# A change to a kernel

A Trainium2 kernel in raw Bass. Each change is traced through the code before it is run; then its result is given, and at the end why.

## The inputs

From the reference program:

~~~python
D_MODEL = 1024
BATCH = 1
SEQ = 256
DEPTH = 2
GRID_W = 64
CTX_LEN = 256
N_MIXERS = 2
N_POOL_LAYERS = (DEPTH + 1) // 2
N_DELTA_LAYERS = DEPTH // 2
NORM_EPS = 1e-6
POOL_WINDOWS = (2, 4, 8, 16)
N_POOL_GROUPS = 4
POOL_GROUP = D_MODEL // N_POOL_GROUPS
DN_HEADS = 8
DN_HEAD_DIM = D_MODEL // DN_HEADS
DN_CONV = 5
DN_CHUNK = 64
PEER_HEADS = 8
PEER_KEY_DIM = 256
PEER_N_KEYS = 128
PEER_N_EXPERTS = PEER_N_KEYS ** 2
PEER_TOPK = 16
PEER_BLOCK = 128
kernel_name = "hybrid_pool_deltanet_peer_dit"
_drawn_inputs = setup_inputs
def setup_inputs(seed: int = 0) -> dict:
    key = jax.random.key(seed)
    ks = jax.random.split(key, 24)
    D = D_MODEL
    f32 = jnp.float32
    nrm = lambda k, shape, s: jax.random.normal(k, shape, f32) * s
    dt = jnp.exp(jax.random.uniform(ks[13], (N_DELTA_LAYERS, 2, DN_HEADS), f32,
                                    minval=float(np.log(1e-3)), maxval=float(np.log(1e-1))))
    return {
        "x": nrm(ks[0], (BATCH, SEQ, D), 1.0),
        "c": nrm(ks[1], (BATCH, D), 1.0),
        "ctx": nrm(ks[2], (BATCH, CTX_LEN, D), 1.0),
        "c_ctx": nrm(ks[3], (D,), 1.0),
        "mod_w": nrm(ks[4], (DEPTH, D, 6 * D), 0.5 * D ** -0.5),
        "mod_b": nrm(ks[5], (DEPTH, 6 * D), 0.02),
        "norm1_g": 1.0 + nrm(ks[6], (DEPTH, D), 0.02),
        "norm2_g": 1.0 + nrm(ks[7], (DEPTH, D), 0.02),
        "pool_w": nrm(ks[8], (N_POOL_LAYERS, N_POOL_GROUPS, POOL_GROUP, POOL_GROUP), POOL_GROUP ** -0.5),
        "pool_scale": 1.0 + nrm(ks[9], (N_POOL_LAYERS, D), 0.1),
        "dn_w_in": nrm(ks[10], (N_DELTA_LAYERS, D, 4 * D + 4 * DN_HEADS), D ** -0.5),
        "dn_conv_w": nrm(ks[11], (N_DELTA_LAYERS, DN_CONV, 3 * D), DN_CONV ** -0.5),
        "dn_a_log": jnp.log(jax.random.uniform(ks[12], (N_DELTA_LAYERS, 2, DN_HEADS), f32, minval=1.0, maxval=16.0)),
        "dn_dt_bias": dt + jnp.log(-jnp.expm1(-dt)),
        "dn_norm_g": 1.0 + nrm(ks[14], (N_DELTA_LAYERS, DN_HEAD_DIM), 0.02),
        "dn_w_out": nrm(ks[15], (N_DELTA_LAYERS, D, D), D ** -0.5),
        "peer_wq": nrm(ks[16], (DEPTH, D, PEER_HEADS * PEER_KEY_DIM), D ** -0.5),
        "peer_keys": nrm(ks[17], (DEPTH, PEER_HEADS, 2, PEER_N_KEYS, PEER_KEY_DIM // 2), (PEER_KEY_DIM // 2) ** -0.5),
        "peer_u": nrm(ks[18], (DEPTH, PEER_N_EXPERTS, D), D ** -0.5),
        "peer_v": nrm(ks[19], (DEPTH, PEER_N_EXPERTS, D), 0.5),
        "final_g": 1.0 + nrm(ks[20], (D,), 0.02),
    }
def setup_inputs(seed=0):
    import zlib
    import numpy as np
    out = dict(_drawn_inputs(seed))
    spreads = {}
    factors = {'ctx': 3.055,
     'c_ctx': 4.378,
     'norm1_g': 4.146,
     'norm2_g': 3.287,
     'dn_norm_g': 8.0,
     'final_g': 2.952}
    for name, (base, spread) in spreads.items():
        noise = np.random.default_rng([zlib.crc32(name.encode()), seed]).standard_normal(out[name].shape)
        drawn = base * np.exp(spread * noise) if base else spread * noise
        out[name] = __import__('jax').numpy.asarray(drawn.astype(out[name].dtype))
    for name, factor in factors.items():
        out[name] = (out[name] * factor).astype(out[name].dtype)
    return out
~~~

## The kernel

This version passes the check below. Parts that the changes do not touch are left out, as marked.

~~~python
from contextlib import ExitStack
import numpy as np
import concourse.bass as bass
import concourse.mybir as mybir
F32 = mybir.dt.float32
F32R = mybir.dt.float32r
BF16 = mybir.dt.bfloat16
U32 = mybir.dt.uint32
ACT = mybir.ActivationFunctionType
ALU = mybir.AluOpType
AX = mybir.AxisListType
P = 128
D = 1024
NC = D // P
T = 256
DEPTH = 2
GRID_W = 64
ROWS = T // GRID_W
EPS = 1e-6
WINDOWS = (2, 4, 8, 16)
HEADS = 8
TOPK = 16
NKEYS = 128
NT = T // P
NQ = 2 * HEADS
NE = NKEYS
NMOD = 6 * NC
MOD_RING = 8
GRP = 512
N_GRP = 6 * D // GRP
NIN = 4 * NC
OCTET, QUAD = 8, 4
N_OCT = T // OCTET
ACT_GATED = 3
RING = 4
AHEAD = 2
L0 = NQ + 2 * NE
W_IN = L0
W_OUT = L0 + NIN
L1 = L0 + NIN + NC
NBLOCKS = L1 + L0
RECTS = [(0, 1), (1, 2), (2, 4), (4, 8), (8, 16)]
RECTS = [(lo, hi, TOPK // (lo + 1)) for lo, hi in RECTS]
PAIRS = [n for lo, hi, n in RECTS for a in range(lo, hi)]
PAIRS[8:] = [1] * 8
OFF = [sum(PAIRS[:a]) for a in range(TOPK)]
NCAND = sum(PAIRS)
TAIL = 8
def build(nc, a, out):
    ctx = ExitStack()
    with ctx:
        def sb(name, shape, dt=F32):
            return ctx.enter_context(nc.sbuf_tensor(name, shape, dt))
        def sem(name):
            return ctx.enter_context(nc.semaphore(name))
        buf = sb("buf", [P, NE, T])
        h_hi = sb("h_hi", [P, NC, T], F32R)
        h_lo = sb("h_lo", [P, NC, T], F32R)
        raw_all = sb("raw", [P, RING, NC, P])
        raw = [raw_all[:, i] for i in range(RING)]
        hi = [sb(f"hi{i}", [P, NC, P], F32R) for i in range(RING)]
        lo = [sb(f"lo{i}", [P, NC, P], F32R) for i in range(RING)]
        mods = sb("mods", [P, DEPTH, NMOD, 2])
        ident = sb("ident", [P, P])
        iota = sb("iota", [P, P])
        eps = sb("eps", [P, 1])
        pmark = sb("pmark", [P, 1])
        table = sb("table", [P, 16])
        gated1 = sb("gated1", [P, 16, P])
        iota_b = sb("iota_b", [P, P], BF16)
        one = sb("one", [P, 1])
        eps_q = sb("eps_q", [P, 1])
        fin_g2 = sb("fin_g2", [P, NC])
# ... lines 74 to 77 left out
        def region(block, shape, dt=F32):
            n = int(np.prod(shape))
            if dt == BF16:
                n //= 2
            v = flat[:, block * T:block * T + n]
            if dt != F32:
                v = v.bitcast(dt)
            names = "abc"[:len(shape)]
            if len(shape) > 1:
                v = v.rearrange(f"p ({' '.join(names)}) -> p {' '.join(names)}",
                                **{c: s for c, s in zip(names[1:], shape[1:])})
            return v
        def at(off, *shape):
            v = flat[:, off:off + int(np.prod(shape))]
            if len(shape) > 1:
                names = "abc"[:len(shape)]
                v = v.rearrange(f"p ({' '.join(names)}) -> p {' '.join(names)}",
                                **{c: s for c, s in zip(names[1:], shape[1:])})
            return v
# ... lines 97 to 123 left out
        WT1, X, BE, E, ET, K_t, KG0, V_t, WT0, U0 = work
        o_acc = region(40, (HEADS, T))
        WT = [WT0, WT1]
        U_t = [U0, at(19456, HEADS, P)]
        KG = [KG0, gated1[:, 0:HEADS, :]]
        QG = [at(13312, HEADS, P), gated1[:, HEADS:, :]]
        AE = [[at(12288 + 512 * q, 4, P) for q in range(2)],
              [g4[q][:, :, :].rearrange("p b t -> p (b t)").rearrange("p (a b) -> p a b", a=4) for q in range(2)]]
        BODIES = [(i // 4, (i // 2) % 2 if i % 2 == 0 else 1 - (i // 2) % 2, i % 2) for i in range(8)]
        M_CUM, M_CHUNK, M_SEG, M_STRICT, M_INCL, M_LEV = 0, 2, 3, 5, 7, 9
# ... lines 134 to 137 left out
        qT = region(96, (NQ, T))
        sc = region(112, (2 * HEADS, 2, NKEYS))
        pY = ctx.enter_context(nc.psum_tensor("pY", [P, 4, 512], F32))
        pS_pair = ctx.enter_context(nc.psum_tensor("pS", [P, 2, 512], F32))
        pG_pair = ctx.enter_context(nc.psum_tensor("pG", [P, 2, 512], F32))
        pS = [pS_pair[:, i] for i in range(2)]
# ... lines 144 to 148 left out
        lo_ready = sem("lo_ready")
        block_done = sem("block_done")
        evacuated = sem("evacuated")
# ... lines 152 to 177 left out
        picksT = sem("picksT")
        e_masked = sem("e_masked")
        e_first = sem("e_first")
        parts_ready = sem("parts_ready")
        first_ready = sem("first_ready")
        rows_gated = sem("rows_gated")
        onehot = sem("onehot")
        gates_mm = sem("gates_mm")
        gated = sem("gated")
        w_hi = sem("w_hi")
        w_lo = sem("w_lo")
        res_in = sem("res_in")
        h_in = sem("h_in")
        out_done = sem("out_done")
        fin_ready = sem("fin_ready")
        def halves(v, *shape):
            names = "abcd"[:len(shape)]
            return v.bitcast(BF16).rearrange(f"p ({' '.join(names)}) -> p {' '.join(names)}", **dict(zip(names[1:], shape[1:])))
        raw_flat = raw_all[:, :, :, :].rearrange("p r c e -> p (r c e)")
        hots = [halves(gated1[:, :, :].rearrange("p a b -> p (a b)"), 4, OCTET, P),
                halves(raw_flat[:, 2 * D:4 * D], 4, OCTET, P)]
        first_rows = halves(raw_flat[:, 0:D], 2, OCTET, P)
        pairs = halves(raw_flat[:, D:2 * D], 4, T, 2)
        i1p, i2p = pairs[:, 0], pairs[:, 1]
        g_pairs = [pairs[:, 2], pairs[:, 3], halves(gT[:, :], T, 2)]
        bank_pair = [pG_pair, pS_pair]
        def mod_slot(j):
            if j < RING:
                return raw[j][:, :, :].rearrange("p c e -> p (c e)").rearrange("p (c e) -> p c e", c=2)
            return region(44 + 4 * j, (2, GRP))
        picks = [g4[i // 2][:, :, :].rearrange("p b t -> p (b t)")[:, (i % 2) * T:(i % 2 + 1) * T] for i in range(3)]
        g_left = g4[1][:, :, :].rearrange("p b t -> p (b t)")[:, T:2 * T]
        U_ROUTE = RING * 2 * HEADS
        NEG = -3.0e38
# ... lines 212 to 241 left out
        e0 = sem("e0")
# ... lines 243 to 259 left out
        KD = 2 * L0
        NKV = 2 * HEADS
# ... lines 262 to 264 left out
        class Chain:
            def __init__(self, eng, s):
                self.eng, self.s, self.n, self.base = eng, s, 0, None
            def loop(self, i, per):
                self.base, self.i, self.per, self.start = self.n, i, per, self.n
            def end(self, trips):
                assert self.n - self.base == self.per, (self.n - self.base, self.per)
                self.n, self.base = self.base + self.per * trips, None
            def link(self, ins):
                self.mark(ins)
                self.wait()
            def mark(self, ins):
                self.n += 1
                ins.then_inc(self.s, 1)
            def wait(self):
                self.eng.wait_ge(self.s, self.n if self.base is None else self.i * self.per + self.n)
        @block.sync
        def _(sp):
            for dst, src in ((small[:, 0:2 * NC], a["cT"]), (ident[:, :], a["ident"]),
                             (small[:, 16:16 + DEPTH * NMOD], a["mod_bT"]),
                             (small[:, 112:112 + 2 * DEPTH * NC], a["gainT"]),
                             (small[:, 144:144 + NC], a["pool_scaleT"])):
                sp.dma_start(dst, src).then_inc(consts_in, 16)
            def adaln_weights(n0, n1):
                with sp.Fori(0, n1 - n0) as n:
                    for j in range(MOD_RING):
                        sp.wait_ge(mod_done, MOD_RING * n + (MOD_RING * n0 + j + 1))
                        sp.dma_start(mod_slot(j), a["mod_wT"][bass.ds(MOD_RING * n + (MOD_RING * n0 + j), 1)]
                                     .rearrange("o p c e -> p (o c) e")).then_inc(mod_in[j], 16)
            adaln_weights(0, 3)
            for dst, src in ((res[0], a["xT"]), (res[1], a["ctxT"]), (counts, a["counts"]), (pool_w, a["pool_wT"])):
                sp.dma_start(dst, src).then_inc(tokens_in, 16)
            adaln_weights(3, DEPTH * N_GRP * RING // MOD_RING)
            def stream(k0, d0, n_blocks):
                with sp.Fori(0, n_blocks // RING) as n:
                    for j in range(RING):
                        sp.wait_ge(lo_ready, RING * n + (k0 + j + 1))
                        sp.dma_start(raw[j][:, :, :], a["blocks"][bass.ds(RING * n + (d0 + j), 1)]
                                     .rearrange("o p c e -> p (o c) e")).then_inc(raw_in[j], 16)
            def stream_peer(g, k0, d0):
                stream(k0, d0, NQ + NE)
                for j in range(RING):
                    if j == AHEAD:
                        sp.wait_ge(gates_mm, N_OCT * (g + 1))
                    sp.wait_ge(lo_ready, k0 + NQ + NE + j + 1)
                    sp.dma_start(raw[j][:, :, :], a["blocks"][d0 + NQ + NE + j]).then_inc(raw_in[j], 16)
                stream(k0 + NQ + NE + RING, d0 + NQ + NE + RING, NE - RING)
            sp.wait_ge(mod_done, MOD_RING + DEPTH * RING * N_GRP)
# ... lines 313 to 319 left out
        def _(act):
            s = nc.scalar
            tables = [0]
            def preload(func):
                s.activation(table[:, tables[0]:tables[0] + 1], eps[:, :], func)
                tables[0] += 1
# ... lines 326 to 328 left out
            def norm(k, x, wait):
                wait()
                s.activation(sq, x, ACT.Square).then_inc(squares, 1)
                act.wait_ge(mean_sq, k + 1)
                if k:
                    act.wait_ge(normed, k)
                s.activation(std, pG[0][:, 0:T], ACT.Sqrt, bias=eps[:, :]).then_inc(std_ready, 1)
            def split_hi(n, k0, j):
                k = RING * n + (k0 + j) if n is not None else k0 + j
                slot = (k0 + j) % RING
                rounds = (k0 + j) // RING + 1
                act.wait_ge(raw_in[slot], (n + rounds) * 16 if n is not None else 16 * rounds)
                act.wait_ge(block_done, k + 1)
                s.copy(hi[slot][:, :, :], raw[slot][:, :, :]).then_inc(hi_ready, 1)
            def h_high(n_normed):
                act.wait_ge(normed, n_normed)
                s.copy(h_hi[:, :, :], nrm).then_inc(h_hi_ready, 1)
            def peer(g, k0, e0, last):
                preload(ACT.Gelu)
                with act.Fori(0, NQ // RING) as n:
                    for j in range(RING):
                        split_hi(n, k0, j + AHEAD)
                        act.wait_ge(block_done, RING * n + (k0 + j + 1 + RING))
                        s.copy(qT[:, bass.ds(RING * n + j, 1), :], pS[j % 2][:, 0:T].unsqueeze(1)).then_inc(evacuated, 1)
                def u_blocks(b0, nb):
                    with act.Fori(0, nb // RING) as n:
                        for j in range(RING):
                            split_hi(n, k0 + NQ + b0, j + AHEAD)
                            act.wait_ge(block_done, RING * n + (k0 + NQ + b0 + j + 1 + RING))
                            s.activation(buf[:, bass.ds(RING * n + (b0 + j), 1), :], pS[j % 2][:, 0:T].unsqueeze(1), ACT.Gelu).then_inc(evacuated, 1)
                act.wait_ge(spilled, (48, 64, 80)[g])
                u_blocks(0, U_ROUTE)
                act.wait_ge(exp_in, g + 1)
                s.activation(top[0], top[0], ACT.Exp).then_inc(exp_done, 1)
                preload(ACT.Gelu)
                u_blocks(U_ROUTE, NE - U_ROUTE)
                def gate_rows(n, o):
                    act.wait_ge(first_ready, 2 * n + (N_OCT * g + o + 1) if n is not None else N_OCT * g + o + 1)
                    for t in range(OCTET - ACT_GATED, OCTET):
                        tok = 16 * n + (8 * o + t) if n is not None else 8 * o + t
                        for q in range(3):
                            i = s.activation(hots[o % 2][:, 1 + q, t, :], first_rows[:, o % 2, t, :], ACT.Copy, scale=picks[q][:, bass.ds(tok, 1)])
                    i.then_inc(rows_gated, 1)
                act.wait_ge(parts_ready, g + 1)
                with act.Fori(0, N_OCT // 2) as n:
                    for o in range(2):
                        gate_rows(n, o)
                kv = k0 + NQ + NE
                act.wait_ge(gated, N_OCT * (g + 1))
                def v_body(n, b0, peel):
                    for j in range(RING):
                        b = RING * n + (b0 + j) if n is not None else b0 + j
                        act.wait_ge(block_done, b + (kv + 1))
                        s.copy(w_h(j), buf[:, bass.ds(b, 1), :] if n is not None else buf[:, b:b + 1, :]).then_inc(w_hi, 1)
                        if not (peel and j + AHEAD >= RING):
                            split_hi(n, kv + b0, j + AHEAD)
                nl = NE // RING - (1 if last else 0)
                with act.Fori(0, nl) as n:
                    v_body(n, 0, False)
                if last:
                    v_body(None, NE - RING, True)
            def w_h(j):
                return h_hi[:, j:j + 1, :]
            def init():
                for j in range(AHEAD):
                    split_hi(None, 0, j)
            def adaln(L, g0, groups):
                with act.Fori(0, groups // 2) as n:
                    for i in range(2):
                        m = 2 * n + (L * N_GRP + g0 + i)
                        act.wait_ge(mod_done, m * RING + RING + MOD_RING)
                        s.copy(row[i], pS[i][0:2, :]).then_inc(row_ready, 1)
            adaln(0, 0, N_GRP)
            act.wait_ge(tokens_in, 16 * 4)
# ... lines 403 to 409 left out
            act.wait_ge(h_in, 16)
            s.copy(h_hi[:, :, :], hn).then_inc(h_hi_ready, 1)
            peer(1, L0, NQ + NE, False)
            def s_evac(k0, e0, nb, f):
                with act.Fori(0, nb // RING) as n:
                    for j in range(RING):
                        split_hi(n, k0, j + AHEAD)
                        act.wait_ge(block_done, RING * n + (k0 + j + 1 + RING))
                        f(n, j)
            def to_pads(c0):
                def f(n, j):
                    act.wait_ge(conv_done, RING * n + (c0 + j + 1))
                    s.copy(pads[j][:, 2:2 + T], pS[j % 2][:, 0:T]).then_inc(evacuated, 1)
                return f
            def to_z(n, j):
                s.activation(zs[:, bass.ds(RING * n + j, 1), :], pS[j % 2][:, 0:T].unsqueeze(1), ACT.Silu).then_inc(evacuated, 1)
            norm(4, res[1], lambda: act.wait_ge(c_in, 16))
            h_high(5)
# ... lines 428 to 453 left out
            def prepare(i, ph, tile, d):
# ... lines 455 to 458 left out
                s.copy(K_t, pyf[:, 0:HEADS, :])
                s.copy(V_t, pyf[:, HEADS:, :]).then_inc(kv_sb, 1)
                act.wait_ge(be1, i + 1)
                for h in range(HEADS):
# ... lines 463 to 501 left out
        def _(ve):
# ... lines 503 to 525 left out
            def norm(k, x, layer, sub, which):
                ve.wait_ge(std_ready, k + 1)
                link(v.reciprocal(inv_std, std))
                link(v.tensor_tensor(hn, x, inv_std.unsqueeze(1).to_broadcast([P, NC, T]), ALU.mult))
                for c in range(NC):
                    ins = v.tensor_scalar(nrm[:, c, :], hn[:, c, :], mods[:, layer, (3 * sub + 1) * NC + c, which:which + 1],
                                          mods[:, layer, 3 * sub * NC + c, which:which + 1], ALU.mult, ALU.add)
                ins.then_inc(normed, 1)
            def box_add(dst, x, y):
                link(v.tensor_tensor(dst, x, y, ALU.add))
            def pool_grid():
                for g, w in enumerate(WINDOWS):
                    x = nrm[:, 2 * g:2 * g + 2, :]
                    xr = x.rearrange("p c (r w) -> p c r w", r=ROWS)
                    A, B = (t_[:, :, :].rearrange("p c n -> p (c n)")[:, 0:2 * ROWS * 96]
# ... lines 541 to 595 left out
            def finish_pool(which, g, x):
                o = pooled[:, 2 * g:2 * g + 2, :]
                link(v.tensor_tensor(o, o, counts[:, which * NC + 2 * g:which * NC + 2 * g + 2, :], ALU.mult))
                link(v.tensor_tensor(o, o, x, ALU.subtract))
            def pool_line():
                for g, w in enumerate(WINDOWS):
                    x = nrm[:, 2 * g:2 * g + 2, :]
                    A, B = (t_[:, :, 0:T + 32] for t_ in box_big)
                    link(v.memset(box_big[0][:, :, :], 0.0))
                    link(v.memset(box_big[1][:, :, :], 0.0))
                    link(v.tensor_copy(A[:, :, 16:16 + T], x))
                    line_windows(A, B, w, T, pooled[:, 2 * g:2 * g + 2, :])
                    finish_pool(1, g, x)
            box_big = box
            def add_branch(k, x, ps_of, layer, sec, which, signal):
                for c in range(NC):
                    i = v.scalar_tensor_tensor(x[:, c, :], ps_of(c), mods[:, layer, sec * NC + c, which:which + 1],
                                               x[:, c, :], ALU.mult, ALU.add)
                i.then_inc(signal, 1)
            def y_chunk(c):
                return pY[:, c // 2, (c % 2) * T:(c % 2) * T + T]
            for k in range(2):
# ... lines 618 to 625 left out
                if k == 0:
                    ve.wait_ge(spilled, 32)
            def split_lo(n, k0, j):
                k = RING * n + (k0 + j) if n is not None else k0 + j
                slot = (k0 + j) % RING
                ve.wait_ge(hi_ready, k + 1)
                v.tensor_tensor(lo[slot][:, :, :], raw[slot][:, :, :], hi[slot][:, :, :].bitcast(F32), ALU.subtract).then_inc(lo_ready, 1)
            def link_max(ins):
                link(ins)
                v.memset(mark[:, 0:1], 0.0)
            def route_unit(u, n, part):
                both = u[:, 0:256]
                without = u[:, 256:512]
                val = u[:, 512:544]
                cand = u[:, 544:600]
                candb = u[:, 608:664]
                best = u[:, 672:688]
                idx = u[:, 704:752].bitcast(U32)
                half = lambda x, hf: x[:, hf * NKEYS:(hf + 1) * NKEYS]
                a = [[val[:, 16 * hf + 8 * r:16 * hf + 8 * r + 8] for r in range(2)] for hf in range(2)]
                a0, a1 = best[:, 0:8], best[:, 8:16]
                if part == 0:
                    link_max(v.tensor_copy(both, sc.rearrange("p u h k -> p u (h k)")[:, bass.ds(n, 1), :].rearrange("p o k -> p (o k)")))
                    v.max(a[0][0], half(both, 0))
                    link_max(v.max(a[1][0], half(both, 1)))
                elif part == 1:
                    for hf in range(2):
                        v.max_index(idx[:, 16 * hf:16 * hf + 8], a[hf][0], half(both, hf))
                        i = v.match_replace(half(without, hf), a[hf][0], half(both, hf), NEG)
                    link_max(i)
                    v.max(a[0][1], half(without, 0))
                    link_max(v.max(a[1][1], half(without, 1)))
                elif part == 2:
                    for hf in range(2):
                        v.max_index(idx[:, 16 * hf + 8:16 * hf + 16], a[hf][1], half(without, hf))
                    for lo_, hi_, nb in RECTS:
                        o = cand[:, OFF[lo_]:OFF[lo_] + (hi_ - lo_) * nb].rearrange("p (a b) -> p a b", b=nb)
                        i = v.tensor_tensor(o, val[:, lo_:hi_].unsqueeze(2).to_broadcast([P, hi_ - lo_, nb]),
                                            val[:, 16:16 + nb].unsqueeze(1).to_broadcast([P, hi_ - lo_, nb]), ALU.add)
                    link_max(i)
                    link_max(v.max(a0, cand[:, 0:NCAND]))
                else:
                    v.max_index(idx[:, 32:40], a0, cand[:, 0:NCAND])
                    link_max(v.match_replace(candb[:, 0:NCAND], a0, cand[:, 0:NCAND], NEG))
                    link_max(v.max(a1, candb[:, 0:NCAND]))
                    link(v.max_index(idx[:, 40:48], a1, candb[:, 0:NCAND]))
                    v.tensor_copy(top[0][:, bass.ds(n, 1), :], best.unsqueeze(1))
                    link(v.tensor_copy(top_idx[:, bass.ds(n, 1), :], idx.unsqueeze(1)))
            UNIT_LINKS = 2 + 2 + 2 + 4
            def peer(g, k0, e0, last):
                kq, ku = k0, k0 + NQ
                with ve.Fori(0, NQ // RING) as n:
                    for j in range(RING):
                        split_lo(n, kq, j + AHEAD)
                if g == 1:
                    ve.wait_ge(spilled, 64)
                for r in range(NT):
                    ve.wait_ge(scores_done, NT * g + r + 1)
                    i = v.tensor_copy(sc[:, 8 * r:8 * r + 8].rearrange("p u h k -> p (u h k)"),
                                      pY[:, :, :].rearrange("p a b -> p (a b)"))
                    i.then_inc(scores_read, 1)
                ve.wait_ge(scores_read, NT * g + NT)
                with ve.Fori(0, 2 * HEADS) as n:
                    ch.loop(n, UNIT_LINKS)
                    for j in range(RING):
                        split_lo(n, ku, j + AHEAD)
                        route_unit(rt, n, j)
                    ch.end(2 * HEADS)
                b = RING * 2 * HEADS
                steps = post_steps()
                for i, st in enumerate(steps):
                    st(g)
                    split_lo(None, ku + b, i + AHEAD)
                b += len(steps)
                while b % RING:
                    split_lo(None, ku + b, AHEAD)
                    b += 1
                assert b <= 88, b
                with ve.Fori(0, (NE - b) // RING) as n:
                    for j in range(RING):
                        split_lo(n, ku + b, j + AHEAD)
                ve.wait_ge(picksT, g + 1)
                ve.wait_ge(lo_ready, RING + k0 + NQ + NE + AHEAD)
                twice = lambda x: x.unsqueeze(2).to_broadcast([P, T, 2])
                v.tensor_copy(g_pairs[0], twice(pG[1][:, 0:T]))
                link(v.tensor_copy(i1p, twice(pG[0][:, 0:T])))
                v.tensor_tensor(g_left, pG[1][:, 0:T], g_pairs[0][:, :, 0], ALU.subtract)
                link(v.tensor_copy(i2p, twice(pG[0][:, T:2 * T])))
                v.tensor_copy(g_pairs[1], twice(g_left))
                link(v.tensor_copy(picks[0], g_pairs[0][:, :, 0]))
                link(v.tensor_tensor(picks[2], g_left, g_pairs[1][:, :, 0], ALU.subtract))
                v.tensor_copy(g_pairs[2], twice(picks[2]))
                link(v.tensor_copy(picks[1], g_pairs[1][:, :, 0]))
                v.memset(mark[:, 4:5], 0.0).then_inc(parts_ready, 1)
                def spread(x, m):
                    return x.rearrange("p t (a b) -> p t a b", b=2)[:, 0:m]
                def per_token(x, tok, m):
                    return x[:, bass.ds(tok, m), :].unsqueeze(2).to_broadcast([P, m, P // 2, 2])
                def onehot_rows(n, o):
                    tok = 16 * n + 8 * o if n is not None else 8 * o
                    one, two = first_rows[:, o % 2], hots[o % 2]
                    cols = iota_b[:, :].rearrange("p (a b) -> p a b", b=2).unsqueeze(1).to_broadcast([P, OCTET, P // 2, 2])
                    v.tensor_tensor(spread(one, OCTET), cols, per_token(i1p, tok, OCTET), ALU.is_equal).then_inc(first_ready, 1)
                    v.tensor_tensor(spread(two[:, 0], OCTET), cols, per_token(i2p, tok, OCTET), ALU.is_equal)
                    ve.wait_ge(first_ready, 2 * n + (N_OCT * g + o + 1) if n is not None else N_OCT * g + o + 1)
                    m = OCTET - ACT_GATED
                    for q in range(3):
                        i = v.tensor_tensor(spread(two[:, 1 + q], m), spread(one, m), per_token(g_pairs[q], tok, m), ALU.mult)
                    i.then_inc(onehot, 1)
                def apply_gates(n, o):
                    ve.wait_ge(gates_mm, 2 * n + (N_OCT * g + o + 1) if n is not None else N_OCT * g + o + 1)
                    x = buf[:, :, bass.ds(16 * n + 8 * o, OCTET)] if n is not None else buf[:, :, 8 * o:8 * o + OCTET]
                    v.tensor_tensor(x, x, bank_pair[o % 2][:, :, :].rearrange("p q (t b) -> p b (q t)", b=P), ALU.mult).then_inc(gated, 1)
# ... lines 739 to 746 left out
                kv = k0 + NQ + NE
                def v_body(n, b0, peel):
                    for j in range(RING):
                        b = RING * n + (b0 + j) if n is not None else b0 + j
                        ve.wait_ge(w_hi, b + (NE * g + 1))
                        v.tensor_tensor(h_lo[:, j:j + 1, :], buf[:, bass.ds(b, 1), :] if n is not None else buf[:, b:b + 1, :],
                                        h_hi[:, j:j + 1, :].bitcast(F32), ALU.subtract).then_inc(w_lo, 1)
                        if not (peel and j + AHEAD >= RING):
                            split_lo(n, kv + b0, j + AHEAD)
# ... lines 756 to 760 left out
            def post_steps():
                A_ = rt[:, 0:256]
                B_ = rt[:, 256:512]
                A3, B3, step3 = (rt[:, o:o + 256].rearrange("p (u k) -> p u k", k=TOPK) for o in (0, 256, 544))
                g16 = rt[:, 512:528]
                g16r = rt[:, 528:544]
                pos = top[1]
                val = top[0]
                hot = region(96, (HEADS, TOPK, TOPK))
                hotm = region(104, (HEADS, TOPK, TOPK))
                def softmax_in(g):
                    link(v.tensor_copy(g16, val[:, :, 0]))
                    v.tensor_tensor(val, val, g16.unsqueeze(2).to_broadcast([P, 16, TOPK]), ALU.subtract).then_inc(exp_in, 1)
                    link(v.tensor_scalar(A3, pos, -(OFF[TAIL] - 1.0), 0.0, ALU.add, ALU.max))
                    link(v.tensor_tensor(B3, pos, A3, ALU.subtract))
                def off_a(m):
                    def f(g):
                        if m < TAIL:
                            link(v.scalar_tensor_tensor(A3, pos, float(OFF[m]), A3, ALU.is_ge, ALU.add))
                        w = float(PAIRS[m - 1] - (m == TAIL))
                        link(v.tensor_scalar(step3, pos, float(OFF[m]), w, ALU.is_ge, ALU.mult))
                        link(v.tensor_tensor(B3, B3, step3, ALU.subtract))
                    return f
                def gather(which, tile, part):
                    pick = (A_ if which == 0 else B_)[:, tile * P:(tile + 1) * P]
                    lst = top[2 + which][:, tile * HEADS:(tile + 1) * HEADS, :]
                    dst = (gi1 if which == 0 else gi2)[:, tile * P:(tile + 1) * P]
                    io = iota[:, 0:TOPK]
                    def f(g):
                        if part == 0:
                            link(v.tensor_tensor(hot.rearrange("p h k a -> p (h k) a"), pick.unsqueeze(2).to_broadcast([P, P, TOPK]),
                                                 io.unsqueeze(1).to_broadcast([P, P, TOPK]), ALU.is_equal))
                        elif part == 1:
                            link(v.tensor_tensor(hotm, hot, lst.unsqueeze(2).to_broadcast([P, HEADS, TOPK, TOPK]), ALU.mult))
                        else:
                            link(v.tensor_reduce(dst.rearrange("p (h k) -> p h k", h=HEADS), hotm, AX.X, ALU.add))
                    return f
                gi1, gi2 = region(112, (256,)), region(113, (256,))
                def softmax_out(g):
                    ve.wait_ge(exp_done, g + 1)
                    link(v.tensor_reduce(g16, val, AX.X, ALU.add))
                    link(v.reciprocal(g16r, g16))
                    link(v.tensor_tensor(val, val, g16r.unsqueeze(2).to_broadcast([P, 16, TOPK]), ALU.mult))
                def done(g):
                    v.tensor_copy(picks[0], gi1)
                    v.tensor_copy(picks[1], gi2)
                    v.tensor_copy(picks[2], val.rearrange("p u k -> p (u k)")).then_inc(picks_ready, 1)
                return ([softmax_in] + [off_a(m) for m in range(1, TAIL + 1)] +
                        [gather(which, tile, part) for which in range(2) for tile in range(NT) for part in range(3)] +
                        [softmax_out, done])
            def h_low(k, src):
                ve.wait_ge(h_hi_ready, k + 1)
                v.tensor_tensor(h_lo[:, :, :], src, h_hi[:, :, :].bitcast(F32), ALU.subtract).then_inc(h_split, 1)
# ... lines 814 to 872 left out
            def mask(i):
                return masks[:, i:i + 1, :].to_broadcast([P, HEADS, P])
            def mask4(i):
                return masks[:, i:i + 1, :].to_broadcast([P, 4, P])
# ... lines 877 to 975 left out
        def _(pool):
# ... lines 977 to 986 left out
            def peer(g):
                pool.wait_ge(h_split, (1, 2, 6)[g])
                pool.dma_start(keys, a["keysT"][g // 2]).then_inc(keys_in, 16)
# ... lines 990 to 997 left out
            peer(1)
            pool.wait_ge(block_done, RING + KD)
            pool.dma_start(res[0], a["x_res"]).then_inc(res_in, 16)
            pool.dma_start(res[1], a["c_res"]).then_inc(c_in, 16)
            for dst, src in ((masks, a["masks"]), (cw, a["conv_wT"]), (w_ab, a["w_abT"]), (ab_c[:, 0:2], a["ab_rows"]),
                             (ab_c[:, 2], a["a_log"]), (out_g, a["out_gT"]), (fin_g2[:, :], a["final_gT"])):
                pool.dma_start(dst, src).then_inc(consts2_in, 16)
            pool.wait_ge(lo_ready, KD + AHEAD + RING)
            with pool.Fori(0, (NKV + NIN) // RING) as n:
                for j in range(RING):
                    slot = (j + AHEAD) % RING
                    pool.wait_ge(hi_ready, RING * n + (KD + j + AHEAD + 1))
                    g_.tensor_tensor(lo[slot][:, :, :], raw[slot][:, :, :], hi[slot][:, :, :].bitcast(F32), ALU.subtract).then_inc(lo_ready, 1)
            for i, (ph, tile, d) in enumerate(BODIES):
                pool.wait_ge(kv_sb, i + 1)
# ... lines 1013 to 1017 left out
                pool.wait_ge(e_masked, i + 1)
                g_.tensor_tensor(E, E, ident[:, :].unsqueeze(1).to_broadcast([P, HEADS, P]), ALU.add).then_inc(e_first, 1)
                if ph:
                    pool.wait_ge(er, i - 3)
# ... lines 1022 to 1027 left out
            peer(2)
            pool.wait_ge(block_done, RING + K2 + L0)
            pool.dma_start(res[0], a["x_res"]).then_inc(res_in, 16)
            pool.wait_ge(normed, 8)
# ... lines 1032 to 1034 left out
        def _(pe):
# ... lines 1036 to 1038 left out
            cs = small[:, 160:160 + 2 * NC].rearrange("p (c b) -> p c b", b=2)
            t_.matmul(pS[0][:, 0:2], ones_mean, inv_d[:, :].to_broadcast([P, 2]), start=True, stop=True).then_inc(mod_done, MOD_RING)
            def adaln(L, g0, groups):
                def products(n, i):
                    for j in range(RING):
                        slot = RING * (i % 2) + j
                        pe.wait_ge(mod_in[slot], n * 16 + (L * N_GRP + g0 + i + 2) // 2 * 16)
                        for c in range(2):
                            mm = t_.matmul(pS[i % 2][0:2, :], cs[:, 2 * j + c, :], mod_slot(slot)[:, c, :],
                                           start=(j == 0 and c == 0), stop=(j == RING - 1 and c == 1))
                        mm.then_inc(mod_done, 1)
                def to_channels(n, i):
                    pe.wait_ge(row_ready, 2 * n + (L * N_GRP + g0 + i + 1))
                    for q in range(GRP // P):
                        col = 16 * n + (8 * (g0 + i) + 2 * q)
                        t_.matmul(pG[L][:, bass.ds(col, 2)], row[i][:, q * P:(q + 1) * P], ident[0:2, 0:2],
                                  start=True, stop=True, skip_group_check=True).then_inc(mods_T, 1)
                products(0, 0)
                with pe.Fori(0, groups // 2 - 1) as n:
# ... lines 1058 to 1064 left out
            adaln(0, 0, N_GRP)
            t_.matmul(pS[0][:, 0:2], ones_mean, inv_d[:, :].to_broadcast([P, 2]), start=True, stop=True).then_inc(block_done, RING)
            t_.matmul(pS[0][:, 0:2], ones_mean, inv_d[:, :].to_broadcast([P, 2]), start=True, stop=True).then_inc(evacuated, 2)
            def norm(k):
                pe.wait_ge(squares, k + 1)
                if k == 0:
                    pe.wait_ge(mod_ready, 1)
                for c in range(NC):
                    mm = t_.matmul(pG[0][:, 0:T], ones_mean, sq[:, c, :], start=(c == 0), stop=(c == NC - 1))
                mm.then_inc(mean_sq, 1)
            def pool_project(k):
                pe.wait_ge(pooled_ready, k + 1)
                for g in range(4):
                    for o in range(2):
                        for i in range(2):
                            mm = t_.matmul(pY[:, g, o * T:(o + 1) * T], pool_w[:, 4 * g + 2 * i + o, :], pooled[:, 2 * g + i, :],
                                           start=(i == 0), stop=(i == 1), skip_group_check=True)
                mm.then_inc(pool_mm, 1)
            def s_block(n, k0, e0, j, w=T):
                slot = (k0 + j) % RING
                out = pS[j % 2][:, 0:w]
                pe.wait_ge(lo_ready, RING * n + (k0 + j + 1 + RING))
                pe.wait_ge(evacuated, RING * n + (e0 + j + 1))
                for c in range(NC):
                    t_.matmul(out, hi[slot][:, c, :], h_hi[:, c, :], start=(c == 0), stop=False)
                    t_.matmul(out, hi[slot][:, c, :], h_lo[:, c, :], start=False, stop=False)
                    mm = t_.matmul(out, lo[slot][:, c, :], h_hi[:, c, :], start=False, stop=(c == NC - 1))
                mm.then_inc(block_done, 1)
                return mm
            def s_blocks(k, e, nb):
                with pe.Fori(0, nb // RING) as n:
                    for j in range(RING):
                        s_block(n, k, e, j)
            def peer(g, k0, e0, last):
                pe.wait_ge(h_split, (1, 2, 6)[g])
                s_blocks(k0, e0, NQ)
                pe.wait_ge(evacuated, 2 + e0 + NQ)
                pe.wait_ge(keys_in, 16 * (g + 1))
                if g == 1:
                    pe.wait_ge(fin_ready, 1)
                for r in range(NT):
                    if r:
                        pe.wait_ge(scores_read, NT * g + r)
                    for q in range(NQ):
                        mm = t_.matmul(pY[:, q // 4, (q % 4) * P:(q % 4 + 1) * P], qT[:, q, r * P:(r + 1) * P], keys[:, q, :],
                                       start=True, stop=True, skip_group_check=True)
                    mm.then_inc(scores_done, 1)
                s_blocks(k0 + NQ, e0 + NQ, NE)
                pe.wait_ge(picks_ready, g + 1)
                for q, (dst, off) in enumerate([(pG[0], 0), (pG[0], T), (pG[1], 0)]):
                    for r in range(NT):
                        mm = t_.transpose(dst[:, off + r * P:off + (r + 1) * P], picks[q][:, r * P:(r + 1) * P], ident[:, :])
                mm.then_inc(picksT, 1)
                def gate_matmuls(n, o):
                    done = 2 * n + (N_OCT * g + o + 1) if n is not None else N_OCT * g + o + 1
                    pe.wait_ge(onehot, done)
                    pe.wait_ge(rows_gated, done)
                    if n is not None:
                        pe.wait_ge(gated, 2 * n + (N_OCT * g + o - 1))
                    for t in range(OCTET):
                        for q in range(3):
                            mm = t_.matmul(bank_pair[o % 2][:, t // QUAD, (t % QUAD) * P:(t % QUAD + 1) * P], hots[o % 2][:, 0, t, :],
                                           hots[o % 2][:, 1 + q, t, :], start=(q == 0), stop=(q == 2), skip_group_check=True)
                    mm.then_inc(gates_mm, 1)
                gate_matmuls(None, 0)
                pe.wait_ge(evacuated, 2 + e0 + NQ + NE)
                gate_matmuls(None, 1)
                with pe.Fori(0, N_OCT // 2 - 1) as n:
                    for o in range(2):
                        gate_matmuls(n, o + 2)
                kv = k0 + NQ + NE
                def v_block(n, b0, j, first, lastb):
                    slot = (kv + j) % RING
                    pe.wait_ge(lo_ready, (RING * n + (kv + b0 + j + 1 + RING)) if n is not None else kv + b0 + j + 1 + RING)
                    pe.wait_ge(w_lo, (RING * n + (NE * g + b0 + j + 1)) if n is not None else NE * g + b0 + j + 1)
                    for c in range(NC):
                        o = pY[:, c // 2, (c % 2) * T:(c % 2) * T + T]
                        w1, w2 = h_hi[:, j, :], h_lo[:, j, :]
                        t_.matmul(o, hi[slot][:, c, :], w1, start=first and c % 2 == 0, stop=False, skip_group_check=True)
                        t_.matmul(o, hi[slot][:, c, :], w2, start=False, stop=False, skip_group_check=True)
                        mm = t_.matmul(o, lo[slot][:, c, :], w1, start=False, stop=lastb, skip_group_check=True)
                    mm.then_inc(block_done, 1)
                for j in range(RING):
                    v_block(None, 0, j, j == 0, False)
                with pe.Fori(0, NE // RING - 1) as n:
                    for j in range(RING):
                        v_block(n, RING, j, False, False)
# ... lines 1152 to 1158 left out
            def ab_project(k, first):
                pe.wait_ge(normed, 5 + k)
                for r in range(NT):
                    for c in range(NC):
                        mm = t_.matmul(pG[1][:, (2 * k + r) * 32:(2 * k + r + 1) * 32], nrm[:, c, r * P:(r + 1) * P], w_ab[:, c, :],
                                       start=(c == 0), stop=(c == NC - 1), skip_group_check=True)
                mm.then_inc(ab_mm, 1)
# ... lines 1166 to 1287 left out
def blocks_of(m):
    return m.reshape(NC, P, -1, P).transpose(2, 1, 0, 3)
def chan(v):
    return np.moveaxis(v.reshape(v.shape[:-1] + (NC, P)), -1, 0)
def chunk_masks():
    r, c = np.arange(P)[:, None], np.arange(P)[None, :]
    same = r // 64 == c // 64
    z = np.zeros((P, P))
    m = [same & (r <= c), same & (r >= c), same, (r < 64) | (z > 0), (r >= 64) | (z > 0)]
    m += [np.where(x, 0.0, -1e30) for x in (same & (r < c), same & (r > c), same & (r <= c), same & (r >= c))]
    for lv in range(6):
        s = 2 ** lv
        x = (r // (2 * s) == c // (2 * s)) & (r % (2 * s) >= s) & (c % (2 * s) < s)
        m += [x, x.T]
    return np.ascontiguousarray(np.stack([np.asarray(x, np.float32) for x in m], 1))
def inverse_counts():
    out = np.zeros((2 * NC, T), np.float32)
    def line(n, w):
        t = np.arange(n)
        return np.clip(t - w // 2 + w, 0, n) - np.clip(t - w // 2, 0, n)
    for g, w in enumerate(WINDOWS):
        out[2 * g:2 * g + 2] = (1.0 / (line(ROWS, w)[:, None] * line(GRID_W, w)[None, :])).reshape(-1)
        out[NC + 2 * g:NC + 2 * g + 2] = 1.0 / line(T, w)
    return np.ascontiguousarray(np.broadcast_to(out, (P, 2 * NC, T)))
def kernel(**x):
# ... lines 1313 to 1343 left out
    aps = {k: nc.dram_tensor("in_" + k, v.shape, mybir.dt.from_np(v.dtype), kind="ExternalInput").ap() for k, v in arrays.items()}
    for k in ("x_res", "x_h", "c_res"):
        aps[k] = nc.dram_tensor("spill_" + k, (P, NC, T), F32, kind="Internal").ap()
    out = nc.dram_tensor("out", (P, NC, T), F32, kind="ExternalOutput").ap()
# ... lines 1348 to 1351 left out
~~~

## The check

Each version is built for the chip and then run in the instruction-level simulator with its race detector on. The run must end, and the outputs must be finite and agree with the reference within bounds. A version can fail by a data race, a semaphore race, a deadlock, NaN or inf, wrong values, a read of memory that it has not written, or a refusal by the build. The simulator fills memory that was never written with NaN and refuses most reads of bytes that still belong to an earlier tile. The race detector takes semaphore waits and drains, with what follows from them, as order. Queue order serves between TensorE's matmuls and transposes, except in the row-tile case below; on another engine it does not order a compute instruction's write after an earlier compute instruction's read, whatever the distance. It also counts as data races, when nothing orders them, two engines on one PSUM bank and 32-partition quadrant, reads included; two matmuls from different row tiles of one tiling mode into one bank and quadrant; and two Pool instructions in which different Q7 cores both read or both write the same 16 partitions, the cores being counted from each operand's start partition. A wait on an engine's compute instruction covers its earlier compute instructions. Most reads of SBUF or PSUM bytes last written under another tensor's name are refused, padding included.

## Change 1, to the kernel above

~~~diff
--- before.py
+++ after.py
@@ -54,8 +54,8 @@
         def sem(name):
             return ctx.enter_context(nc.semaphore(name))
         buf = sb("buf", [P, NE, T])
-        h_hi = sb("h_hi", [P, NC, T], F32R)
-        h_lo = sb("h_lo", [P, NC, T], F32R)
+        h_both = sb("h_both", [P, 2, NC, T], F32R)
+        h_hi, h_lo = h_both[:, 0], h_both[:, 1]
         raw_all = sb("raw", [P, RING, NC, P])
         raw = [raw_all[:, i] for i in range(RING)]
         hi = [sb(f"hi{i}", [P, NC, P], F32R) for i in range(RING)]
@@ -190,6 +190,7 @@
         h_in = sem("h_in")
         out_done = sem("out_done")
         fin_ready = sem("fin_ready")
+        activated = sem("activated")
         def halves(v, *shape):
             names = "abcd"[:len(shape)]
             return v.bitcast(BF16).rearrange(f"p ({' '.join(names)}) -> p {' '.join(names)}", **dict(zip(names[1:], shape[1:])))
@@ -348,14 +349,13 @@
                 with act.Fori(0, NQ // RING) as n:
                     for j in range(RING):
                         split_hi(n, k0, j + AHEAD)
-                        act.wait_ge(block_done, RING * n + (k0 + j + 1 + RING))
-                        s.copy(qT[:, bass.ds(RING * n + j, 1), :], pS[j % 2][:, 0:T].unsqueeze(1)).then_inc(evacuated, 1)
                 def u_blocks(b0, nb):
                     with act.Fori(0, nb // RING) as n:
                         for j in range(RING):
                             split_hi(n, k0 + NQ + b0, j + AHEAD)
-                            act.wait_ge(block_done, RING * n + (k0 + NQ + b0 + j + 1 + RING))
-                            s.activation(buf[:, bass.ds(RING * n + (b0 + j), 1), :], pS[j % 2][:, 0:T].unsqueeze(1), ACT.Gelu).then_inc(evacuated, 1)
+                            act.wait_ge(evacuated, RING * n + (2 + e0 + NQ + b0 + j + 1))
+                            b = buf[:, bass.ds(RING * n + (b0 + j), 1), :]
+                            s.activation(b, b, ACT.Gelu).then_inc(activated, 1)
                 act.wait_ge(spilled, (48, 64, 80)[g])
                 u_blocks(0, U_ROUTE)
                 act.wait_ge(exp_in, g + 1)
@@ -674,9 +674,15 @@
             UNIT_LINKS = 2 + 2 + 2 + 4
             def peer(g, k0, e0, last):
                 kq, ku = k0, k0 + NQ
+                def add_halves(n, b0, j, dst):
+                    ve.wait_ge(block_done, RING * n + (kq + b0 + j + 1 + RING) if n is not None else kq + b0 + j + 1 + RING)
+                    v.tensor_reduce(dst, pS[(b0 + j) % 2].rearrange("p (o a t) -> p o t a", o=1, a=2), AX.X, ALU.add).then_inc(evacuated, 1)
+                def u_sum(n, b0, j):
+                    add_halves(n, NQ + b0, j, buf[:, bass.ds(RING * n + (b0 + j), 1), :] if n is not None else buf[:, b0 + j:b0 + j + 1, :])
                 with ve.Fori(0, NQ // RING) as n:
                     for j in range(RING):
                         split_lo(n, kq, j + AHEAD)
+                        add_halves(n, 0, j, qT[:, bass.ds(RING * n + j, 1), :])
                 if g == 1:
                     ve.wait_ge(spilled, 64)
                 for r in range(NT):
@@ -689,21 +695,26 @@
                     ch.loop(n, UNIT_LINKS)
                     for j in range(RING):
                         split_lo(n, ku, j + AHEAD)
+                        u_sum(n, 0, j)
                         route_unit(rt, n, j)
                     ch.end(2 * HEADS)
                 b = RING * 2 * HEADS
                 steps = post_steps()
                 for i, st in enumerate(steps):
+                    split_lo(None, ku + b, i + AHEAD)
+                    u_sum(None, b, i)
                     st(g)
-                    split_lo(None, ku + b, i + AHEAD)
                 b += len(steps)
                 while b % RING:
                     split_lo(None, ku + b, AHEAD)
+                    u_sum(None, b, 0)
                     b += 1
                 assert b <= 88, b
                 with ve.Fori(0, (NE - b) // RING) as n:
                     for j in range(RING):
                         split_lo(n, ku + b, j + AHEAD)
+                        u_sum(n, b, j)
+                ve.wait_ge(activated, NE * (g + 1))
                 ve.wait_ge(picksT, g + 1)
                 ve.wait_ge(lo_ready, RING + k0 + NQ + NE + AHEAD)
                 twice = lambda x: x.unsqueeze(2).to_broadcast([P, T, 2])
@@ -1091,13 +1102,26 @@
                     mm = t_.matmul(out, lo[slot][:, c, :], h_hi[:, c, :], start=False, stop=(c == NC - 1))
                 mm.then_inc(block_done, 1)
                 return mm
+            def pair_block(n, k0, e0, j):
+                slot = (k0 + j) % RING
+                out = pS[j % 2]
+                pe.wait_ge(lo_ready, RING * n + (k0 + j + 1 + RING))
+                pe.wait_ge(evacuated, RING * n + (e0 + j + 1))
+                for c in range(NC):
+                    t_.matmul(out, hi[slot][:, c, :], h_both[:, :, c, :], start=(c == 0), stop=False, skip_group_check=True)
+                    mm = t_.matmul(out[:, 0:T], lo[slot][:, c, :], h_hi[:, c, :], start=False, stop=(c == NC - 1), skip_group_check=True)
+                mm.then_inc(block_done, 1)
+            def pair_blocks(k, e, nb):
+                with pe.Fori(0, nb // RING) as n:
+                    for j in range(RING):
+                        pair_block(n, k, e, j)
             def s_blocks(k, e, nb):
                 with pe.Fori(0, nb // RING) as n:
                     for j in range(RING):
                         s_block(n, k, e, j)
             def peer(g, k0, e0, last):
                 pe.wait_ge(h_split, (1, 2, 6)[g])
-                s_blocks(k0, e0, NQ)
+                pair_blocks(k0, e0, NQ)
                 pe.wait_ge(evacuated, 2 + e0 + NQ)
                 pe.wait_ge(keys_in, 16 * (g + 1))
                 if g == 1:
@@ -1109,7 +1133,7 @@
                         mm = t_.matmul(pY[:, q // 4, (q % 4) * P:(q % 4 + 1) * P], qT[:, q, r * P:(r + 1) * P], keys[:, q, :],
                                        start=True, stop=True, skip_group_check=True)
                     mm.then_inc(scores_done, 1)
-                s_blocks(k0 + NQ, e0 + NQ, NE)
+                pair_blocks(k0 + NQ, e0 + NQ, NE)
                 pe.wait_ge(picks_ready, g + 1)
                 for q, (dst, off) in enumerate([(pG[0], 0), (pG[0], T), (pG[1], 0)]):
                     for r in range(NT):
~~~

### Trace

1. The hunks, in order.
 - Allocation: `h_hi` and `h_lo` become views of one tensor `h_both` [P, 2, NC, T] F32R.
 - New semaphore `activated`.
 - ACT `peer`: the query copy out of `pS` to `qT` goes. `u_blocks` waits on `evacuated`, runs Gelu in place in `buf`, and increments `activated`.
 - DVE `peer`: `add_halves` reduces the two halves of a `pS` bank into `qT` or `buf` and increments `evacuated`. It is called in the query loop, the routing loop, the post-step loop, the padding loop and the tail loop. In the post-step loop `split_lo` moves before `st(g)`. A wait `activated >= NE * (g + 1)` is added.
 - PE: `pair_block` runs one 512-column matmul for hi×(h_hi, h_lo) and one 256-column matmul for lo×h_hi, used for both query and u blocks.

2. Is `h_both` legal? `h_both[:, :, c, :]` is [P, 2, 256], so 512 moving columns. The Trainium skill's TensorE page allows 128×512 and one bank of output. `pS[j % 2]` is 512 fp32, exactly one 2 KiB bank. Total bytes are unchanged: two tensors of 8 KiB per partition become one of 16 KiB. `h_hi[:, j, :]` and `h_hi[:, j:j + 1, :]` still index [P, NC, T]. The writers remain the ACT copy and the DVE subtraction, and PE waits for `h_split` before its first read. This closes.

3. Does the accumulation give the right sum? At c = 0 the 512-wide matmul has `start=True`, which clears the whole bank and overwrites all 512 columns. The lo matmul then adds onto columns 0..255, and for c = 1..7 both add. The left half holds hi·h_hi + lo·h_hi and the right half hi·h_lo. `rearrange("p (o a t) -> p o t a", o=1, a=2)` pairs column t with 256 + t, and the reduce over X sums them: the same three products as `s_block`. The right half never gets `stop=True`; the PSUM page says `last_mm` has no observable effect, and `skip_group_check` is given. Only one tensor input comes from PSUM, and the output goes to SBUF. This closes.

4. Query loop, g = 0, assuming k0 = e0 = 0 as the startup counts imply. `init` did `split_hi` for k = 0, 1, so `hi_ready` = 2. ACT trip 0 splits k = 2, 3, then k = 4 waits `block_done >= 5`, i.e. block 0 finished, since `block_done` starts at RING = 4. DVE splits lo of k = 2, then waits `block_done >= 5`. PE block 0 needs `lo_ready >= 5` and `evacuated >= 1`, where PE gave 2 at the start. DVE then raises `evacuated` to 3. PE block 2 waits for `evacuated >= 3`, so bank 0 is not overwritten before the reduce. Trip 3 ends with hi and lo of k = 17 and `evacuated` = 18, which meets `2 + e0 + NQ`. No cycle here.

5. Can the DVE writes of `buf` race the spill DMAs? ACT keeps `act.wait_ge(spilled, (48, 64, 80)[g])`, but DVE waits visibly only for g = 1. The first u trip on DVE is `split_lo(n, ku, 0 + AHEAD)`, waiting `hi_ready >= ku + 3`. That increment comes from ACT's first `split_hi` in `u_blocks`, issued after ACT's `spilled` wait. `u_sum` follows it, so the order holds through `hi_ready`.

6. Routing loop with ACT `u_blocks(0, 64)`: `U_ROUTE = RING * 2 * HEADS` = 64. ACT step j splits hi of u block j + 2, then waits `evacuated >= 2 + e0 + NQ + j + 1`. DVE step j splits lo of u block j + 2, sums block j and makes exactly that increment. For a middle trip n = 8, j = 1, ACT splits u block 35 and waits for block 33; DVE consumes 35 and sums 33. PE block 33 needs lo of 33, from two steps before. Gelu reads a block only after its sum. This runs.

7. Last routing trip: n = 15, j = 3. ACT calls `split_hi(n, k0 + NQ, j + AHEAD)`, with k = 60 + 16 + 5 = 81, u block 65. `hi_ready` becomes 82. DVE waits for `hi_ready >= 82` in its matching `split_lo`, passes, and sums block 63. `evacuated` becomes 2 + 16 + 64 = 82, which ACT's final wait of this phase needs, and Gelu of block 63 runs.

8. What comes next on ACT? Its next lines are `act.wait_ge(exp_in, g + 1)`, the Exp with `exp_done`, a preload, and only then `u_blocks(U_ROUTE, NE - U_ROUTE)`. The first `split_hi` of that call has k = 16 + 64 + 2 = 82, the increment that brings `hi_ready` to 83. Thus no hi block past k = 81 exists until `exp_in >= 1`.

9. What comes next on DVE? `b` = 64, and step i = 0 now starts with `split_lo(None, ku + b, i + AHEAD)`: k = 16 + 64 + 2 = 82, so `ve.wait_ge(hi_ready, 83)`. Then would come `u_sum(None, 64, 0)`, and only after both `st(g)` = `softmax_in`, which carries `.then_inc(exp_in, 1)`. The increment that ACT needs stands behind a DVE wait for a hi block that ACT makes after that very wait.

10. Could another increment open the cycle? `exp_in` is incremented in the printed code only by `softmax_in`. `hi_ready` comes from ACT's `split_hi`, and its counts fit exactly: `init` 2, queries 16, u blocks 64, total 82. Lines are left out of `peer`, but ACT's sequence from `spilled` through `u_blocks(U_ROUTE, …)` is printed whole, as is the DVE loop. Even another source on a third engine would have to break the k + 1 numbering that `split_lo` uses. The old order ran `st(g)` first, so `exp_in` was raised before the wait for 83. The swap closes the cycle: DVE waits for ACT's `hi_ready` 83, ACT waits for DVE's `exp_in` 1.

11. PE cannot help: u block 64 has its lo and can finish, u block 65 likewise with `evacuated` at 82 (it needs 16 + 65 + 1 = 82). Block 66 needs lo of 66, the same stuck split. All three engines stop, in the first group, on every schedule.

12. Remaining places, briefly. The `activated` wait counts NE per group, and ACT makes 64 + 64 = 128 increments, so it matches. Had the steps run, `done` reads `gi1`, `gi2` and `val` without a DVE wait, while lo of u block 88 is now made before `done`. Block 88's later write could meet the `val` read only if `top[0]` lies there, and that allocation is left out. Blocks 112 and 113, which hold `gi1` and `gi2`, need later lo splits issued after `done`, so those are ordered. This question lies behind the stop anyway.

13. Ranking: the arithmetic, the operands and the spill order closed. The certain fault is the cycle between `ve.wait_ge(hi_ready, 83)` and `act.wait_ge(exp_in, 1)` at the first post step of group 0, before any later possible race. The forecast is a deadlock.

Verdict before the run: it deadlocks (chance of passing: 3 in 100).

### Result

The version deadlocked.

~~~text
DeadlockException: Deadlock detected!
simulate(): machine quiescent with 14 timeline(s) still parked — deadlock:
  Core 0: DVE waits for ACT, ACT waits for DVE.
  The program has branches, so an instruction said to be still to come may never run.
  Core 0: DVE is stuck at I-3194 (TensorTensor, kernel.py:632): hi_ready (Sem104) is 82 and must be >= 83. ACT I-900 (TensorCopy, kernel.py:343) would add 1, but comes 7 instructions after I-883, where ACT is stuck; 57 more instructions would add to it.
  Core 0: ACT is stuck at I-883 (Activa
~~~

## Trying a fix

Steps 8 to 10 found it: DVE's wait for `hi_ready` 83, now at 82, precedes `softmax_in`, whose `exp_in` ACT likely awaits at I-883; the message is cut there. `st(g)` must run before its step's `split_lo`; moving it back also keeps `done` ahead of lo block 88.

~~~diff
--- before.py
+++ after.py
@@ -702,7 +702,7 @@
                 steps = post_steps()
                 for i, st in enumerate(steps):
+                    st(g)
                     split_lo(None, ku + b, i + AHEAD)
                     u_sum(None, b, i)
-                    st(g)
                 b += len(steps)
                 while b % RING:
~~~

`softmax_in` raises `exp_in` without needing a new block, so ACT reaches `u_blocks(U_ROUTE, NE - U_ROUTE)` and splits block 66. All counts stay. The 23 steps end with `done` before lo of block 88, so PE orders its sum after the scratch reads. The risk is a hidden race between the new DVE writes and left-out allocations; the printed waits appear to cover them, so a pass is likely. Chance of passing: 84 in 100.

The patched version passed the check.

The run confirms that the cycle is gone and that no race or wrong value appears in the simulator; the patched version was not run on a chip. The patch cures the fault and keeps the paired matmuls and the DVE sums. It gives up the early place of `split_lo` and `u_sum` in this loop: both now wait behind each post step. No other printed loop has the slip. The order around `done` was not tested alone.

## Why change 1 failed

The rule comes from the code: an increment may not stand behind a wait that its own waiter can satisfy only after it has received that increment. Before the change `st(g)` ran ahead of `split_lo` in each post step, and that order protected these lines. A chip would hang too, since both engines wait for ever on these semaphores. The Trainium skill's page on debugging hangs names unsatisfiable semaphore waits as a cause.

The trace in hindsight. The forecast was right. Steps 8 and 9 decided it, and both hold. Step 4 assumed k0 = e0 = 0, since the call for group 0 is left out; the printed 82 and 83 bear out k0 = 0, while they say nothing of e0. Step 12 rested partly on the left-out allocation of `top[0]`. Its doubt about u block 88 falls away in the patched version: lo of block 88 is again made after `done`, and the later sum waits on PE work that needs it. The failing run never reached that place, so whether there was a race in it is not shown.

To carry over. When a wait is moved ahead of a step, check what that step signals and whether the engine being waited for needs that signal first, using real semaphore counts.
